# A change to a kernel

A Trainium2 kernel in Tile. Each change is traced through the code before it is run; then its result is given, and at the end why.

## The inputs

From the reference program:

~~~python
D_MODEL = 1024
BATCH = 1
SEQ = 1024
DEPTH = 1
DEC_BATCH = 1
DEC_SEQ = 2048
PAST_LEN = 128
GRID_W = 64
N_MEM = 256
HEAD_DIM = 64
N_HEADS = 8
N_KV_HEADS = 2
ATTN_W = N_HEADS * HEAD_DIM
KV_W = N_KV_HEADS * HEAD_DIM
POOL_W = 256
POOL_WINDOWS = (2, 4, 8, 16)
POOL_GROUP = POOL_W // len(POOL_WINDOWS)
N_XHEADS = 4
XATTN_W = N_XHEADS * HEAD_DIM
MIX_W = POOL_W + ATTN_W + XATTN_W
IN_W = 2 * POOL_W + 2 * ATTN_W + 2 * KV_W + 2 * XATTN_W
Q_BLOCK = 128
ROPE_THETA = 10000.0
ROPE_PAIRS = HEAD_DIM // 4
EPS = 1e-6
kernel_name = "hybrid_pool_gqa_memory_encoder"
SPLITS = [int(i) for i in np.cumsum([POOL_W, POOL_W, ATTN_W, KV_W, KV_W, ATTN_W, XATTN_W])]
_drawn_inputs = setup_inputs
def setup_inputs(seed: int = 0) -> dict:
    key = jax.random.key(seed)
    ks = jax.random.split(key, 16)
    f32 = jnp.float32
    def gain(k, shape):
        return 1.0 + 0.02 * jax.random.normal(k, shape, f32)
    return {
        "x_prompt": jax.random.normal(ks[0], (BATCH, SEQ, D_MODEL), f32),
        "x_sample": jax.random.normal(ks[1], (DEC_BATCH, DEC_SEQ, D_MODEL), f32),
        "mem_prompt": jax.random.normal(ks[2], (BATCH, N_MEM, D_MODEL), f32),
        "mem_sample": jax.random.normal(ks[3], (DEC_BATCH, N_MEM, D_MODEL), f32),
        "norm_pre": gain(ks[4], (DEPTH, D_MODEL)),
        "norm_post": gain(ks[5], (DEPTH, D_MODEL)),
        "w_in": jax.random.normal(ks[6], (DEPTH, D_MODEL, IN_W), f32) * D_MODEL ** -0.5,
        "pool_w": jax.random.normal(ks[7], (DEPTH, len(POOL_WINDOWS), POOL_GROUP, POOL_GROUP), f32) * POOL_GROUP ** -0.5,
        "pool_scale": 1.0 + 0.1 * jax.random.normal(ks[8], (DEPTH, POOL_W), f32),
        "q_norm": gain(ks[9], (DEPTH, HEAD_DIM)),
        "k_norm": gain(ks[10], (DEPTH, HEAD_DIM)),
        "mem_norm": gain(ks[11], (DEPTH, D_MODEL)),
        "w_mem_kv": jax.random.normal(ks[12], (DEPTH, D_MODEL, 2 * XATTN_W), f32) * D_MODEL ** -0.5,
        "w_out": jax.random.normal(ks[13], (DEPTH, MIX_W, D_MODEL), f32) * MIX_W ** -0.5,
    }
def setup_inputs(seed=0):
    import zlib
    import numpy as np
    out = dict(_drawn_inputs(seed))
    spreads = {}
    factors = {'norm_pre': 2.757, 'norm_post': 3.824, 'q_norm': 8.0, 'k_norm': 8.0, 'mem_norm': 8.0}
    for name, (base, spread) in spreads.items():
        noise = np.random.default_rng([zlib.crc32(name.encode()), seed]).standard_normal(out[name].shape)
        drawn = base * np.exp(spread * noise) if base else spread * noise
        out[name] = __import__('jax').numpy.asarray(drawn.astype(out[name].dtype))
    for name, factor in factors.items():
        out[name] = (out[name] * factor).astype(out[name].dtype)
    return out
~~~

## The kernel

This version passes the check below. Parts that the changes do not touch are left out, as marked.

~~~python
from contextlib import ExitStack
import concourse.bass as bass
import concourse.tile as tile
from concourse import mybir
from concourse.masks import make_identity
F32 = mybir.dt.float32
F32R = mybir.dt.float32r
AF = mybir.ActivationFunctionType
ALU = mybir.AluOpType
AX = mybir.AxisListType
PSUM = bass.MemoryType.PSUM
DRAM = bass.MemoryType.DRAM
D = 1024
NC = D // 128
EPS = 1e-6
NMEM = 256
SEQS = (("prompt", 1024), ("sample", 2048))
WINDOWS = (2, 4, 8, 16)
def encoder(ctx, tc, I, O):
    nc = tc.nc
    dram = ctx.enter_context(tc.tile_pool(name="scratch", bufs=1, space=DRAM))
    def scratch(name, shape):
        return dram.tile(shape, F32, name=name, tag=name)
    blocks = [(s, b) for s, (_, T) in enumerate(SEQS) for b in range(T // 512)]
    DQ = {}
    DQX = {}
    DG = {}
# ... lines 28 to 32 left out
        for kind in range(4):
            DG[s, b, kind] = scratch(f"dg{s}_{b}_{kind}", [128, 4, 2, 128])
    DP = [scratch(f"dp{s}", [128, 2, T]) for s, (_, T) in enumerate(SEQS)]
    DK = [scratch(f"dk{s}", [2, 3, 64, T]) for s, (_, T) in enumerate(SEQS)]
    DV = [scratch(f"dv{s}", [2, 128, T // 128, 64]) for s, (_, T) in enumerate(SEQS)]
    DKM = scratch("dkm", [2, 2, 64, 2, 2, NMEM])
    DVM = [scratch(f"dvm{s}", [128, 2, 4, 64]) for s in range(2)]
    const = ctx.enter_context(tc.tile_pool(name="const", bufs=1))
    ident = const.tile([128, 128], F32, name="ident")
    make_identity(nc, ident)
    mhalf = const.tile([128, 8], F32, name="mhalf")
    nc.vector.memset(mhalf, -0.5)
    def rsqrt(pool, ss, n, count, tag):
        r = pool.tile([128, n], F32, name="rs", tag=tag)
        nc.vector.tensor_scalar(out=r, in0=ss, scalar1=1.0 / count, scalar2=EPS,
                                op0=ALU.mult, op1=ALU.add)
        nc.gpsimd.tensor_tensor(out=r, in0=r, in1=mhalf[:, 0:n], op=ALU.pow)
        return r
    def split(hi, lo, src):
        nc.scalar.copy(out=hi, in_=src)
        nc.vector.tensor_tensor(out=lo, in0=src, in1=hi.bitcast(F32), op=ALU.subtract)
    KH, DH, DL, V = [], [], [], []
    K2, lanes32, rows64 = [], [], []
    def open_early():
        for kind in range(2):
            KH.append(early.tile([128, 2048], F32R, name=f"KH{kind}"))
        DH.append(early.tile([128, 2048], F32R, name="DH0"))
        DL.append(early.tile([128, 2048], F32R, name="DL0"))
        K2.append(early.tile([128, 2, 2, NMEM], F32R, name="K2"))
        lanes32.extend(early.tile([128, 32], F32, name=f"top{n}") for n in range(2))
        rows64.extend(early.tile([128, 512], F32R, name=f"rows{n}") for n in range(2))
        for t in lanes32:
            nc.vector.memset(t, 0.0)
        for t in rows64:
            nc.vector.memset(t.bitcast(F32), 0.0)
    has_K, has_V = set(), set()
    def load_K(s, kind, tiles, which):
        if (s, kind, which) in has_K:
            return
        has_K.add((s, kind, which))
        if kind == 2:
            nc.sync.dma_start(out=K2[0].bitcast(F32), in_=DKM[s].rearrange("j d c x m -> (j d) c x m"))
            return
        for h in range(2):
            for a in range(0, SEQS[s][1], 1024):
                nc.sync.dma_start(out=tiles[kind][64 * h:64 * h + 64, a:a + 1024].bitcast(F32),
                                  in_=DK[s][kind][which, :, a:a + 1024])
    def load_V(s, kind):
        has_V.add((s, kind))
        if kind == 2:
            nc.sync.dma_start(out=V[2], in_=DVM[s])
            return
        for a in range(0, SEQS[s][1] // 128, 8):
            nc.sync.dma_start(out=V[kind][:, a:a + 8], in_=DV[s][kind][:, a:a + 8])
    raws = {}
    def load_w_out(c):
        raws[c] = dbl.tile([128, D], F32, name="raw", tag=("y", "xr")[c % 2], bufs=1)
        nc.sync.dma_start(out=raws[c], in_=I["w_out"][0, 128 * c:128 * c + 128])
    def split_w_out(c):
        raw = raws.pop(c)
        nc.scalar.copy(out=wo_hi[:, c], in_=raw)
        nc.gpsimd.tensor_tensor(out=wo_lo[:, c], in0=raw, in1=wo_hi[:, c].bitcast(F32), op=ALU.subtract)
    def load_npost():
        nc.sync.dma_start(out=npost, in_=I["norm_post"].broadcast_to([128, D]))
    def lanes_to_rows(t, name):
        r = early.tile([128, 32], F32, name="rows32", tag=f"r{name}", bufs=2)
        nc.vector.transpose(out=r, in_=t)
        return r
    BASE = (2, 4, 6)
    class Group:
        def __init__(self, n, s, p, kind):
            self.n, self.s, self.p, self.kind = n, s, p, kind
            T = SEQS[s][1]
            self.chunks = 2 if kind == 2 else T // 128
            self.parts = 1 if kind == 2 else T // 512
            self.pieces = [(0, j) for j in range(2)] if kind == 2 else \
                [(a, lane) for a in range(self.parts) for lane in range(4)]
            self.P, self.S = {}, {}
        def load(self):
            s, p, kind = self.s, self.p, self.kind
            load_K(s, kind, KH, 0)
            self.q = early.tile([128, 2, 512], F32R, name="q", tag="q", bufs=4)
            src = DQX[s, p // 2][p % 2].rearrange("j d x c q -> (j d) x (c q)") if kind == 2 else \
                DQ[s, p, kind].rearrange("j d x t i q -> (j d) x (t i q)")
            nc.sync.dma_start(out=self.q.bitcast(F32), in_=src)
            self.top = lanes32[self.n % 2]
            self.rows = rows64[self.n % 2]
            if self.parts > 1:
                self.nb = early.tile([128, self.parts, 8], F32, name="nb", tag="nb", bufs=2)
        def load_late(self):
            s, p, kind = self.s, self.p, self.kind
            if (s, kind) not in has_V:
                load_V(s, kind)
            self.gate = dbl.tile([128, 2, 2, 128], F32, name="gate", tag="gate", bufs=4)
            g = DG[s, p // 2, 1 + kind][:, 2 * p % 4:2 * p % 4 + 2]
            if kind < 2:
                nc.sync.dma_start(out=self.gate, in_=g)
                return
            for i in range(2):
                nc.sync.dma_start(out=self.gate[:, i], in_=g[:, :, i])
        def largest(self, n):
            a, lane = self.pieces[n]
            S = psn.tile([128, 1024], F32, name="N", tag="N")
            if self.kind == 2:
                for x in range(2):
                    for j in range(2):
                        h = slice(64 * j, 64 * j + 64)
                        nc.tensor.matmul(S[:, 512 * j + 256 * x:512 * j + 256 * x + 256],
                                         lhsT=self.q[h, 0, 256 * lane + 128 * x:256 * lane + 128 * x + 128],
                                         rhs=K2[0][h, lane, 0], start=True, stop=True)
                S = S.rearrange("p (j x k) -> p j x k", j=2, x=2)
                out = self.top[:, 0:8].rearrange("p (j i x) -> p j i x", j=2, i=2)[:, :, lane]
            else:
                for j in range(2):
                    h = slice(64 * j, 64 * j + 64)
                    nc.tensor.matmul(S[:, 512 * j:512 * j + 512],
                                     lhsT=self.q[h, 0, 128 * lane:128 * lane + 128],
                                     rhs=KH[self.kind][h, 512 * a:512 * a + 512], start=True, stop=True)
                S = S.rearrange("p (j k) -> p j k", j=2)
                out = self.nb[:, a].rearrange("p (j i) -> p j i", j=2)[:, :, lane]
            nc.vector.tensor_reduce(out=out, in_=S, axis=AX.X, op=ALU.max, negate=True)
            if n == len(self.pieces) - 1:
                self.shift()
        def shift(self):
            if self.parts > 1:
                nc.vector.tensor_reduce(out=self.top[:, 0:8], in_=self.nb.rearrange("p a i -> p i a"),
                                        axis=AX.X, op=ALU.min)
                load_K(self.s, self.kind, DH, 1)
                load_K(self.s, self.kind, DL, 2)
            r = lanes_to_rows(self.top, "top")
            for j in range(2):
                row = self.rows[64 * j:64 * j + 1].rearrange("o (i b r) -> o i b r", b=4, r=32)
                for b in range(4):
                    nc.sync.dma_start(out=row[:, :, b].bitcast(F32), in_=r[32 * b + 4 * j:32 * b + 4 * j + 4])
        def weights(self, k):
            self.P[k] = dbl.tile([128, 2, 512], F32, name="P", tag="P", bufs=PBUFS)
            halves = [(slice(64 * j, 64 * j + 64), 512 * j) for j in range(2)]
            keys = slice(128 * k, 128 * k + 128)
            if k < 2:
                self.S[k] = pss.tile([128, 1024], F32, name="S", tag="S")
                for h, at in halves:
                    nc.tensor.matmul(self.S[k][:, at:at + 512], lhsT=ones_r[h], rhs=self.rows[h],
                                     start=True, stop=False, skip_group_check=True)
            S = self.S[k % 2]
            for n, (kx, qx) in enumerate(((0, 0), (0, 1), (1, 0))):
                for i in range(2 if self.kind == 2 else 1):
                    x, w = (256 * i, 256) if self.kind == 2 else (0, 512)
                    for h, at in halves:
                        K = K2[0][h, i, kx, keys] if self.kind == 2 else (DH, DL)[kx][self.kind][h, keys]
                        nc.tensor.matmul(S[:, at + x:at + x + w], lhsT=K, rhs=self.q[h, qx, x:x + w],
                                         start=False, stop=n == 2, skip_group_check=True)
            nc.scalar.activation(out=self.P[k].rearrange("p j q -> p (j q)"), in_=S, func=AF.Exp)
        def sums(self, k):
            if k == 0:
                return
            if k == 1:
                self.z = dbl.tile([128, 2, 512], F32, name="z", tag="z")
            flat = "p j q -> p (j q)"
            z, P = self.z.rearrange(flat), self.P[k].rearrange(flat)
            a = self.P[0].rearrange(flat) if k == 1 else z
            cut = CUT[self.s]
            if cut:
                nc.gpsimd.tensor_tensor(out=z[:, :cut], in0=a[:, :cut], in1=P[:, :cut], op=ALU.add)
            nc.vector.tensor_tensor(out=z[:, cut:], in0=a[:, cut:], in1=P[:, cut:], op=ALU.add)
        def values(self, ks):
            if ks[0] == 0:
                self.acc = psa.tile([128, 512], F32, name="acc", tag="acc")
            for k in ks:
                P = self.P.pop(k)
                for i in range(2 if self.kind == 2 else 1):
                    x = slice(256 * i, 256 * i + 256) if self.kind == 2 else slice(0, 512)
                    for j in range(2):
                        v = V[2][:, k, 2 * i + j] if self.kind == 2 else V[self.kind][:, k]
                        nc.tensor.matmul(self.acc[64 * j:64 * j + 64, x], lhsT=v, rhs=P[:, j, x],
                                         start=(k, i) == (0, 0), stop=k == self.chunks - 1,
                                         skip_group_check=True)
        def totals(self):
            self.zt = psa.tile([128, 512], F32, name="acc", tag="acc")
            for q in range(4):
                nc.tensor.matmul(self.zt[32 * q:32 * q + 32, 0:256], lhsT=ones,
                                 rhs=self.z[:, q // 2, 256 * (q % 2):256 * (q % 2) + 256],
                                 start=True, stop=True)
        def take(self):
            self.o = self.gate.rearrange("p i t q -> p (i t q)")
            nc.vector.tensor_tensor(out=self.o, in0=self.acc, in1=self.o, op=ALU.mult)
        def inverse(self):
            r = dbl.tile([128, 8, 32], F32, name="rz", tag="rz", bufs=1)
            nc.vector.transpose(out=r.rearrange("p b r -> p (b r)"), in_=self.zt[:, 0:256])
            one = dbl.tile([128, 8], F32, name="ro", tag="ro", bufs=1)
            nc.vector.reciprocal(out=one, in_=r[:, :, 0])
            nc.vector.tensor_copy(out=r, in_=one.unsqueeze(2).broadcast_to([128, 8, 32]))
            self.gz = dbl.tile([128, 512], F32, name="gz", tag="gz")
            back = self.gz[:, 0:256]
            nc.vector.transpose(out=back, in_=r.rearrange("p b r -> p (b r)"))
            rows = dram.tile([4, 256], F32, name="rows", tag="rows", bufs=4)
            nc.sync.dma_start(out=rows, in_=back[0:128:32])
            for j in range(2):
                src = rows[2 * j:2 * j + 2].rearrange("l q -> (l q)").unsqueeze(0)
                nc.sync.dma_start(out=self.gz[64 * j:64 * j + 64], in_=src.broadcast_to([64, 512]))
        def mix_out(self, slot, pair):
            store_mix(slot, pair, BASE[self.kind], self.o, self.gz,
                      "p (t c q) -> p c t q" if self.kind < 2 else "p (c t q) -> p c t q")
    def store_mix(slot, pair, c, a, b, v="p (c t q) -> p c t q"):
        a, b = a.rearrange(v, c=2, t=2), b.rearrange(v, c=2, t=2)
        e = nc.vector if pair.last else nc.gpsimd
        e.tensor_tensor(out=a, in0=a, in1=b, op=ALU.mult)
        def high():
            nc.scalar.copy(out=pair.parts()[0][:, c:c + 2], in_=a)
        def low():
            hi, lo = [m[:, c:c + 2] for m in pair.parts()]
            e.tensor_tensor(out=lo, in0=a, in1=hi.bitcast(F32), op=ALU.subtract)
        free = max(slot, pair.free)
        at(free + 0.4, high)
        at(free + 0.6, low)
    class Pair:
        def __init__(self, s, p):
            self.s, self.p = s, p
            self.last = (s, p) == (0, SEQS[0][1] // 256 - 1)
            self.mix = None
        def load_pool(self):
            s, p = self.s, self.p
            t = 2 * p % 4
            self.g = own.tile([128, 2, 2, 128], F32, name="pg", tag="pg")
            self.u = own.tile([128, 2, 256], F32, name="pu", tag="pu")
            for c in range(2):
                nc.sync.dma_start(out=self.g[:, c], in_=DG[s, p // 2, 0][:, t:t + 2, c])
            nc.sync.dma_start(out=self.u, in_=DP[s][:, :, 256 * p:256 * p + 256])
        def parts(self):
            if self.mix is None:
                self.mix = [own.tile([128, NC, 2, 128], F32R, name="mix", tag=f"mix{hl}") for hl in range(2)]
            return self.mix
        def pool(self, slot):
            store_mix(slot, self, 0, self.u.rearrange("p c q -> p (c q)"),
                      self.g.rearrange("p c t q -> p (c t q)"))
        def todo(self):
            tiles = [Output(self, x) for x in range(2)]
            order = (0, 1, 2, 3, 6, 7, 4, 5)
            if self.last:
                return [(o, h, c, c == order[0], c == order[-1]) for cs in (order[:6], order[6:])
                        for o in tiles for h in range(2) for c in cs]
            out = []
            for o in tiles:
                for h in range(2):
                    out += [(o, h, c, c == order[0], c == order[-1]) for c in order]
            return out
    class Output:
        def __init__(self, pair, x):
            self.pair, self.x, self.last = pair, x, pair.last
            self.s, self.t = pair.s, 2 * pair.p + x
            self.both = None
        def start(self):
            s, t = self.s, self.t
            tag = dict(tag="P", bufs=PBUFS) if self.last else dict(tag="xr", bufs=1)
            self.xr = dbl.tile([128, D], F32, name="xr", **tag)
            nc.sync.dma_start(out=self.xr, in_=I[("x_prompt", "x_sample")[s]][0, 128 * t:128 * t + 128])
            tag = dict(tag="P", bufs=PBUFS) if self.last else dict(tag="y", bufs=1)
            self.y = dbl.tile([128, D], F32, name="y", **tag)
            self.ss = dbl.tile([128, 2], F32, name="ssy", tag="ssy")
        def piece(self, h, c, first, final):
            if self.last:
                if self.both is None:
                    self.start()
                    self.both = pss.tile([128, 1024], F32, name="S", tag="S")
                ps = self.both[:, 512 * h:512 * h + 512]
            else:
                if first:
                    self.ps = pso.tile([128, 512], F32, name="py", tag="py")
                ps = self.ps
            mh, ml = [m[:, c, self.x] for m in self.pair.mix]
            cols = slice(512 * h, 512 * h + 512)
            nc.tensor.matmul(ps, lhsT=mh, rhs=wo_hi[:, c, cols], start=first, stop=False)
            nc.tensor.matmul(ps, lhsT=mh, rhs=wo_lo[:, c, cols], start=False, stop=False)
            nc.tensor.matmul(ps, lhsT=ml, rhs=wo_hi[:, c, cols], start=False, stop=final)
        def half_out(self, h):
            if not self.last:
                if h == 0:
                    self.start()
                nc.scalar.copy(out=self.y[:, 512 * h:512 * h + 512], in_=self.ps)
        def square(self, h):
            junk = own.tile([128, 512], mybir.dt.bfloat16, name="junk2", tag="junk2")
            src = self.both if self.last else self.y
            nc.scalar.activation(out=junk, in_=src[:, 512 * h:512 * h + 512], func=AF.Square,
                                 accum_out=self.ss[:, h:h + 1])
        def norm(self):
            s1 = dbl.tile([128, 1], F32, name="s1", tag="s1")
            nc.vector.tensor_tensor(out=s1, in0=self.ss[:, 0:1], in1=self.ss[:, 1:2], op=ALU.add)
            self.r = rsqrt(dbl, s1, 1, D, "rsy")
        def out(self):
            s, t, x, y = self.s, self.t, self.xr, self.y
            n = 2 if self.last else 1
            for h in range(n):
                c = slice(D // n * h, D // n * h + D // n)
                nc.vector.scalar_tensor_tensor(out=y[:, c], in0=(self.both if self.last else y)[:, c],
                                               scalar=self.r[:, 0:1], in1=npost[:, c],
                                               op0=ALU.mult, op1=ALU.mult)
                (nc.vector if h else nc.gpsimd).tensor_tensor(out=x[:, c], in0=x[:, c], in1=y[:, c], op=ALU.add)
                nc.sync.dma_start(out=O[("y_prompt", "y_sample")[s]][0, 128 * t:128 * t + 128, c],
                                  in_=x[:, c])
    CUT = (0, 512)
    HOLD = (12, 21)
    LEAD, PBUFS = 1, 5
    pairs = [Pair(s, p) for s in (1, 0) for p in range(SEQS[s][1] // 256)]
    groups = []
    for pair in pairs:
        kinds = (2, 0, 1) if pair is pairs[0] else (0, 2, 1)
        pair.groups = [Group(len(groups) + n, pair.s, pair.p, kind) for n, kind in enumerate(kinds)]
        groups += pair.groups
    turns = [(g, k) for g in groups for k in range(0, g.chunks, 2)]
    later = {}
    def at(turn, f, *args):
        later.setdefault(round(turn, 2), []).append((f, args))
    def due(turn):
        for f, args in later.pop(round(turn, 2), ()):
            f(*args)
    first = {}
    for n, (g, k) in enumerate(turns):
        first.setdefault(g, n)
    fill, until = [], [0]
    def open_fill(pair, turn):
        fill.extend(pair.todo())
        n = pairs.index(pair) + 1
        until[0] = first[pairs[n].groups[0]] + HOLD[pairs[n].s] if n < len(pairs) else turn
    for pair in pairs:
        ends = [first[g] + g.chunks // 2 - 1 for g in pair.groups]
        at(min(ends), pair.load_pool)
        pair.free = 6 if pair is pairs[0] else first[pair.groups[0]] + HOLD[pair.s]
        at(min(ends) + 2, pair.pool, min(ends) + 2)
        for g in pair.groups:
            wait = first[g] + g.chunks // 2 + 2
            at(wait + 0.6, g.mix_out, wait + 1, pair)
        at(max(max(ends) + 5, pair.free + 1), open_fill, pair, max(max(ends) + 5, pair.free + 1))
    value_runs, sums_at = {}, {}
    for g in groups:
        n, c = first[g], g.chunks // 2
        at(n + 0.2, g.load_late)
        for k in range(c):
            value_runs[n + k + 1] = g, [2 * k, 2 * k + 1]
        at(n + c + 0.6, g.take)
        sums_at[n + c + 1] = g
    for c in range(NC):
        at(2 + c, load_w_out, c)
        at(3 + c + 0.6, split_w_out, c)
    at(4 + NC, load_npost)
    looks, n = {}, len(turns)
    left = {g: list(range(len(g.pieces))) for g in groups}
    while any(left.values()):
        n -= 1
        for _ in range(2):
            able = [g for g in groups if left[g] and first[g] - LEAD > n]
            if able:
                looks.setdefault(n, []).insert(0, (able[0], left[able[0]].pop()))
    ahead = [x for n in sorted(looks) if n < 0 for x in looks[n]]
    loads = {}
    for n in looks:
        for g, k in looks[n]:
            if k == 0:
                loads.setdefault(max(n - 2, -1), []).append(g)
    def look(turn):
        if looks.get(turn):
            g, n = looks[turn].pop(0)
            g.largest(n)
    order = {mybir.EngineType.PE, mybir.EngineType.Activation, mybir.EngineType.DVE,
             mybir.EngineType.Pool}
    def look_ahead():
        if ahead:
            g, n = ahead.pop(0)
            g.largest(n)
    with ExitStack() as p1:
        one = p1.enter_context(tc.tile_pool(name="p1one", bufs=1))
        two = p1.enter_context(tc.tile_pool(name="p1two", bufs=2))
        big = p1.enter_context(tc.tile_pool(name="p1big", bufs=2))
        front = ExitStack()
        fone = front.enter_context(tc.tile_pool(name="p1fone", bufs=1, side="right"))
        ftwo = front.enter_context(tc.tile_pool(name="p1ftwo", bufs=2, side="right"))
        heads, heads2 = ExitStack(), ExitStack()
        pst = heads.enter_context(tc.tile_pool(name="pst", bufs=2, space=PSUM, side="right"))
        psz = p1.enter_context(tc.tile_pool(name="psz", bufs=4, space=PSUM))
        SB = [("mem", 0, 1, 0)] + [("tok", s, 2, 2 * i) for s, (_, T) in enumerate(SEQS)
                                   for i in range(T // 1024)]
        def rows(sb, blk, i):
            kind, s, _, b0 = SB[sb]
            if kind == "mem":
                return I[("mem_prompt", "mem_sample")[i // 2]][0, 128 * (i % 2):128 * (i % 2) + 128]
            t = 512 * (b0 + blk) + 128 * i
            return I[("x_prompt", "x_sample")[s]][0, t:t + 128]
        gains = {}
        def hT_block(sb, blk):
            kind = SB[sb][0]
            hi = big.tile([128, NC, 512], F32R, name="hT_hi", tag="hT_hi")
            lo = big.tile([128, NC, 512], F32R, name="hT_lo", tag="hT_lo")
            for i in range(4):
                x = ftwo.tile([128, D], F32, name="x", tag="x", bufs=4)
                nc.sync.dma_start(out=x, in_=rows(sb, blk, i))
                if kind not in gains:
                    gains[kind] = fone.tile([128, D], F32, name="gain", tag="gain")
                    src = I["mem_norm" if kind == "mem" else "norm_pre"]
                    nc.sync.dma_start(out=gains[kind], in_=src.broadcast_to([128, D]))
                junk = fone.tile([128, D], mybir.dt.bfloat16, name="junk", tag="junk")
                ss = ftwo.tile([128, 1], F32, name="ss", tag="ss")
                nc.scalar.activation(out=junk, in_=x, func=AF.Square, accum_out=ss)
                r = rsqrt(ftwo, ss, 1, D, "rsx")
                nc.vector.scalar_tensor_tensor(out=x, in0=x, scalar=r[:, 0:1], in1=gains[kind],
                                               op0=ALU.mult, op1=ALU.mult)
                for half in range(2):
                    pt = pst.tile([128, 4, 128], F32, name="pt", tag="pt")
                    for c in range(4):
                        cc = 4 * half + c
                        nc.tensor.transpose(out=pt[:, c], in_=x[:, 128 * cc:128 * cc + 128],
                                            identity=ident)
                    cs = slice(4 * half, 4 * half + 4)
                    split(hi[:, cs, 128 * i:128 * i + 128], lo[:, cs, 128 * i:128 * i + 128], pt)
            return hi, lo
        def weights(src, pieces, cuts=1):
            n = sum(w for _, w in pieces)
            raw = big.tile([128, NC, 384], F32, name="wraw", tag="wraw", bufs=1)
            hi = big.tile([128, NC, 384], F32R, name="w_hi", tag="w_hi")
            lo = big.tile([128, NC, 384], F32R, name="w_lo", tag="w_lo")
            for q in range(cuts):
                cs, at = slice(NC // cuts * q, NC // cuts * (q + 1)), 0
                for start, w in pieces:
                    cols = src[:, start:start + w].rearrange("(c p) f -> p c f", p=128)
                    nc.sync.dma_start(out=raw[:, cs, at:at + w], in_=cols[:, cs])
                    at += w
                split(hi[:, cs, 0:n], lo[:, cs, 0:n], raw[:, cs, 0:n])
            return hi, lo
        def product(ps, terms, beside=lambda: None):
            n = len(terms)
            for c, (sh, sl, mh, ml) in enumerate(terms):
                nc.tensor.matmul(ps, lhsT=sh, rhs=mh, start=c == 0, stop=False)
                nc.tensor.matmul(ps, lhsT=sh, rhs=ml, start=False, stop=False)
                nc.tensor.matmul(ps, lhsT=sl, rhs=mh, start=False, stop=c == n - 1)
                if c % 2:
                    beside()
        def natural(hT, w, i, col, width):
            ps = psz.tile([128, 512], F32, name="pz", tag="pz")
            tk = slice(128 * i, 128 * i + 128)
            product(ps[:, 0:width], [(hT[0][:, c, tk], hT[1][:, c, tk],
                                      w[0][:, c, col:col + width], w[1][:, c, col:col + width])
                                     for c in range(NC)])
            return ps[:, 0:width]
        def transposed(hT, w, col, *beside):
            ps = psz.tile([128, 512], F32, name="pz", tag="pz")
            f = slice(col, col + 128)
            product(ps, [(w[0][:, c, f], w[1][:, c, f], hT[0][:, c], hT[1][:, c]) for c in range(NC)], *beside)
            return ps
        NTT = SEQS[1][1] // 128
        def rope_tables():
            out = []
            raw = [ftwo.tile([128, NTT, 64], F32, name="ropec", tag="ropec", bufs=1),
                   ftwo.tile([128, NTT, 64], F32, name="ropes", tag="ropes", bufs=1)]
            for r, key in zip(raw, ("rope_c", "rope_s")):
                nc.sync.dma_start(out=r, in_=I[key])
            for key in ("k_norm", "q_norm"):
                g = fone.tile([128, 2, 64], F32, name="hg", tag="hg" + key)
# ... lines 487 to 495 left out
                for j in range(2):
                    if key == "q_norm":
                        t = raw[j]
                    else:
                        t = fone.tile([128, NTT, 64], F32, name="ropek", tag=f"ropek{j}")
# ... lines 501 to 506 left out
        def norm_rope(ps, parts, tt):
            n = sum(h for h, _ in parts)
            w = 64 * n
            z = ftwo.tile([128, 384], F32, name="z", tag="z")
            sq = ftwo.tile([128, 384], F32, name="sq", tag="sq")
            t1 = ftwo.tile([128, 384], F32, name="t1", tag="t1")
            nc.scalar.copy(out=z[:, 0:w], in_=ps[:, 0:w])
            nc.scalar.activation(out=sq[:, 0:w], in_=ps[:, 0:w], func=AF.Square)
            ss = ftwo.tile([128, 6], F32, name="ssh", tag="ssh")
# ... lines 516 to 540 left out
        steps = [fone.tile([128, 128], F32, name=f"kprev{n}") for n in range(2)]
        def heads_transposed(src, npair, keys=None):
            pt = pst.tile([128, 4, 128], F32, name="ptq", tag="ptq")
            for c in range(npair):
                nc.tensor.transpose(out=pt[:, c], in_=src[:, 128 * c:128 * c + 128], identity=ident)
            o = ftwo.tile([128, 2, 3, 128], F32R, name="qst", tag="qst")
            split(o[:, 0, 0:npair], o[:, 1, 0:npair], pt[:, 0:npair])
            if keys is not None:
                old = steps[keys % 2]
                d = pt[:, 1]
                if keys > 1:
                    d = ftwo.tile([128, 128], F32, name="kstep", tag="kstep")
# ... lines 553 to 556 left out
        def store_heads(o, c, dst, j):
            nc.sync.dma_start(out=dst, in_=o[64 * j:64 * j + 64, :, c].bitcast(F32))
        def group_n0(s, b, hT, w):
            for i in range(4):
                tt = 4 * b + i
                ps = natural(hT, w, i, 0, 384)
                o = heads_transposed(norm_rope(ps, [(6, rope["q"])], tt), 3)
                for j in range(2):
                    nc.sync.dma_start(
                        out=DQ[s, tt // 2, 0][j, :, :, tt % 2],
                        in_=o[64 * j:64 * j + 64, :, 0:2].bitcast(F32))
                    store_heads(o, 2, DQ[s, tt // 2, 1][j, :, :, tt % 2, 0], j)
        def group_n1(s, b, hT, w):
            if not rope:
                rope.update(zip("qk", rope_tables()))
            for i in range(4):
                tt = 4 * b + i
                ps = natural(hT, w, i, 0, 384)
                vst = ftwo.tile([128, 2, 64], F32, name="vst", tag="vst")
# ... lines 576 to 583 left out
        poolw = one.tile([128, 2, 128], F32, name="poolw")
        pscale = one.tile([128, 2], F32, name="pscale")
        invw = one.tile([128, 2], F32, name="invw")
        edge = one.tile([128, 2, 16], F32, name="edge")
        def pool_constants():
            nc.vector.memset(poolw, 0.0)
            nc.sync.dma_start(out=edge, in_=I["pool_edge"])
            for g in range(4):
                p = slice(64 * (g % 2), 64 * (g % 2) + 64)
                nc.sync.dma_start(out=poolw[p, g // 2, 64 * (g % 2):64 * (g % 2) + 64],
                                  in_=I["pool_w"][0, g])
                nc.vector.memset(invw[p, g // 2:g // 2 + 1], 1.0 / WINDOWS[g])
            nc.sync.dma_start(out=pscale, in_=I["pool_scale"][0].rearrange("(c p) -> p c", p=128))
        pool_state = {}
        def pool_chunk(s, b, c, ps):
            if not pool_state:
                pool_constants()
            T = SEQS[s][1]
            first, last = b == 0, 512 * (b + 1) == T
            L = 512 + 32
            u = two.tile([128, L], F32, name="u", tag=f"u{c}")
# ... lines 605 to 613 left out
            s2 = one.tile([128, L], F32, name="s2", tag="s2")
            s4 = one.tile([128, L], F32, name="s4", tag="s4")
            sm = one.tile([128, L], F32, name="sm", tag="sm")
            def add(out, a, sh, lo, hi, rows_):
                nc.gpsimd.tensor_tensor(out=out[rows_, lo:hi], in0=a[rows_, lo - sh[0]:hi - sh[0]],
                                        in1=a[rows_, lo + sh[1]:hi + sh[1]], op=ALU.add)
# ... lines 620 to 641 left out
            while at < hi:
                n = min(512, hi - at)
                pm = pst.tile([128, 512], F32, name="pm", tag="ptq")
# ... lines 645 to 651 left out
        def gate_chunk(s, b, kind, c, ps):
            g = big.tile([128, 512], F32, name="gst", tag="gst")
            nc.scalar.activation(out=g, in_=ps, func=AF.Silu)
            nc.sync.dma_start(out=DG[s, b, kind][:, :, c],
                              in_=g.rearrange("p (i t) -> p i t", t=128))
        def qx_chunk(s, b, c, ps):
            o = big.tile([128, 2, 512], F32R, name="qxst", tag="qxst", bufs=1)
            split(o[:, 0], o[:, 1], ps)
            for j in range(2):
                for hl in range(2):
                    nc.sync.dma_start(
                        out=DQX[s, b][:, j, :, hl, c].rearrange("p d q -> d p q"),
                        in_=o[64 * j:64 * j + 64, hl].rearrange("d (p q) -> d p q", p=2).bitcast(F32))
        CH = [(0, pool_chunk, (0,)), (128, pool_chunk, (1,)),
# ... lines 666 to 669 left out
        def chunks_group(chunks):
            def run(s, b, hT, w, *beside):
                for k, (_, f, args) in enumerate(chunks):
                    f(s, b, *args, transposed(hT, w, 128 * k, *beside))
            pieces = []
            for col, _, _ in chunks:
                if pieces and pieces[-1][0] + pieces[-1][1] == col:
                    pieces[-1] = (pieces[-1][0], pieces[-1][1] + 128)
                else:
                    pieces.append((col, 128))
            return pieces, run
        w_in = I["w_in"][0]
        w_mem = I["w_mem_kv"][0]
# ... lines 683 to 685 left out
        def mem_k(s, b, hT, w):
            for c in range(2):
                ps = transposed(hT, w, 128 * c)
                o = big.tile([128, 2, 512], F32R, name="qxst", tag="qxst", bufs=1)
                nc.vector.tensor_scalar(out=ps, in0=ps, scalar1=0.125, scalar2=None, op0=ALU.mult)
                split(o[:, 0], o[:, 1], ps)
                for j in range(2):
                    for hl in range(2):
                        nc.sync.dma_start(
                            out=DKM[:, j, :, c, hl].rearrange("s d m -> d s m"),
                            in_=o[64 * j:64 * j + 64, hl].rearrange("d (s m) -> d s m", s=2).bitcast(F32))
        def mem_v(s, b, hT, w):
            for i in range(4):
                ps = natural(hT, w, i, 0, 256).rearrange("p (h d) -> p h d", d=64)
                vst = ftwo.tile([128, 4, 64], F32, name="vmst", tag="vmst", bufs=1)
                nc.scalar.copy(out=vst, in_=ps)
                nc.sync.dma_start(out=DVM[i // 2][:, i % 2], in_=vst)
        mem_groups = [(w_mem, [(256, 256)], mem_v), (w_mem, [(0, 256)], mem_k)]
        def groups_of(sb):
            return mem_groups if SB[sb][0] == "mem" else tok_groups
        def first_weights(sb):
            src, pieces, _ = groups_of(sb)[0]
            return weights(src, pieces, cuts=2 if sb == 0 else 1)
        cur = [hT_block(0, 0)]
        nxt_w = first_weights(0)
        rope = {}
        early = psn = None
        for sb, (kind, s, nb, b0) in enumerate(SB):
            groups = groups_of(sb)
            nxt = []
            for gi, (src, pieces, run) in enumerate(groups):
                w = nxt_w
                if gi + 1 < len(groups):
                    nxt_w = weights(groups[gi + 1][0], groups[gi + 1][1])
                elif sb + 1 < len(SB):
                    nxt_w = first_weights(sb + 1)
                final = gi + 1 == len(groups)
                last = sb + 1 == len(SB)
                if last and gi == 3:
                    front.close()
                    early = ctx.enter_context(tc.tile_pool(name="early", bufs=1, side="right", reuse_waits="tile"))
                    open_early()
                    for g in loads.pop(-1):
                        g.load()
                if last and gi == 3:
                    heads.close()
                    psn = heads2.enter_context(tc.tile_pool(name="psn", bufs=2, space=PSUM, side="right", reuse_waits="tile"))
                for blk in range(nb):
                    if kind == "mem" and gi == 0 and blk == 0:
                        nxt.append(hT_block(sb + 1, 0))
                    if last and final:
                        with tc.manual_schedule(engines={mybir.EngineType.PE}):
                            run(s, b0 + blk, cur[blk], w, look_ahead)
                    else:
                        run(s, b0 + blk, cur[blk], w)
                    if final and sb + 1 < len(SB) and len(nxt) < SB[sb + 1][2]:
                        nxt.append(hT_block(sb + 1, len(nxt)))
            cur = nxt
    heads2.close()
    def pool(name, bufs, space=bass.MemoryType.SB):
        return ctx.enter_context(tc.tile_pool(name=name, bufs=bufs, space=space, reuse_waits="tile"))
    own = pool("p2one", 1)
    dbl = pool("p2two", 2)
    psn = pool("psn2", 1, PSUM)
    pss = pool("pss", 2, PSUM)
    psa = pool("psa", 1, PSUM)
    pso = pool("pso", 1, PSUM)
    ones = own.tile([128, 32], F32, name="ones")
    nc.vector.memset(ones, 1.0)
    ones_r = own.tile([128, 128], F32R, name="ones_r")
    nc.vector.memset(ones_r.bitcast(F32), 1.0)
    DH.append(own.tile([128, 2048], F32R, name="DH1"))
    DL.append(own.tile([128, 2048], F32R, name="DL1"))
    V += [own.tile([128, 16, 64], F32, name=f"V{kind}") for kind in range(2)]
    V.append(own.tile([128, 2, 4, 64], F32, name="V2"))
    wo_hi = own.tile([128, NC, D], F32R, name="wo_hi")
    wo_lo = own.tile([128, NC, D], F32R, name="wo_lo")
    npost = own.tile([128, D], F32, name="npost")
    def project(turn):
        n = -(-len(fill) // max(1, until[0] - turn)) if fill else 0
        for _ in range(n):
            out, h, c, start, final = fill.pop(0)
            out.piece(h, c, start, final)
            if final:
                if h == 0 and not out.last:
                    for m in sorted(later):
                        for x in [x for x in later[m] if x[0].__name__ in ("square", "norm", "out")]:
                            later[m].remove(x)
                            x[0](*x[1])
                out.half_out(h)
                at(turn + 0.6, out.square, h)
                if h == 1:
                    at(turn + 1, out.norm)
                    at(turn + 1.6, out.out)
                yield
        yield
    with tc.manual_schedule(engines=order):
        turn = 0
        while turn < len(turns) or later or fill:
            g, k = turns[turn] if turn < len(turns) else (None, 0)
            before, kb = turns[turn - 1] if 0 < turn <= len(turns) else (None, 0)
            for x in loads.get(turn, ()):
                x.load()
            due(turn)
            look(turn)
            if before:
                before.sums(kb + 1)
            due(turn + 0.2)
            if g:
                g.weights(k)
                g.weights(k + 1)
            look(turn)
            if turn in sums_at:
                sums_at[turn].totals()
                sums_at[turn].inverse()
            if g:
                g.sums(k)
            due(turn + 0.4)
            pieces = project(turn)
            if turn in sums_at or (fill and until[0] > turn):
                next(pieces)
            if turn in value_runs:
                h, ks = value_runs[turn]
                h.values(ks)
            for _ in pieces:
                pass
            due(turn + 0.6)
            turn += 1
_INS = ("x_prompt", "x_sample", "mem_prompt", "mem_sample", "norm_pre", "norm_post", "w_in", "pool_w",
        "pool_scale", "q_norm", "k_norm", "mem_norm", "w_mem_kv", "w_out")
def _shape_constants():
    import numpy as np
    T = SEQS[1][1]
    freqs = np.power(np.float32(10000.0), -np.arange(16, dtype=np.float32) / np.float32(16))
    t = np.arange(T)
    row = (t // 64).astype(np.float32)[:, None] * freqs
    col = (t % 64).astype(np.float32)[:, None] * freqs
    c = np.concatenate([np.cos(row), np.cos(row), np.cos(col), np.cos(col)], axis=1)
    s = np.concatenate([-np.sin(row), np.sin(row), -np.sin(col), np.sin(col)], axis=1)
    edge = np.ones((128, 2, 16), np.float32)
    for g, w in enumerate(WINDOWS):
        p = slice(64 * (g % 2), 64 * (g % 2) + 64)
        for i in range(8):
            edge[p, g // 2, i] = w / (i + w - w // 2 - max(0, i - w // 2))
            e = i - 8
            edge[p, g // 2, 8 + i] = w / (min(0, e + w - w // 2) - (e - w // 2))
    c, s = [np.ascontiguousarray(x.astype(np.float32).reshape(T // 128, 128, 64).transpose(1, 0, 2))
            for x in (c, s)]
    return {"rope_c": c, "rope_s": s, "pool_edge": edge}
def kernel(**inputs):
    import numpy as np
# ... lines 837 to 841 left out
    I = {n: nc.dram_tensor(n, a.shape, mybir.dt.from_np(a.dtype), kind="ExternalInput").ap()
         for n, a in arrays.items()}
    O = {"y_" + n: nc.dram_tensor("y_" + n, (1, T, D), F32, kind="ExternalOutput").ap() for n, T in SEQS}
    with tile.TileContext(nc, schedule_with_timeline_sim=True) as tc, ExitStack() as ctx:
        encoder(ctx, tc, I, O)
    r = run_bass_kernel_spmd(nc, [arrays], core_ids=[0])
    return tuple(r.results[0]["y_" + n] for n, _ in SEQS)
~~~

## The check

Each version is built for the chip and then run in the instruction-level simulator with its race detector on. The run must end, and the outputs must be finite and agree with the reference within bounds. A version can fail by a data race, a semaphore race, a deadlock, NaN or inf, wrong values, a read of memory that it has not written, or a refusal by the build. The simulator fills memory that was never written with NaN and refuses most reads of bytes that still belong to an earlier tile. Tile gives a tile its slot at its first write; tiles of one tag take their slots in the order in which the code first writes them, while other ready work may be reordered; a deadlock over slots is found when the kernel is built. The race detector takes semaphore waits and drains, with what follows from them, as order. Queue order serves between TensorE's matmuls and transposes, except in the row-tile case below; on another engine it does not order a compute instruction's write after an earlier compute instruction's read, whatever the distance. It also counts as data races, when nothing orders them, two engines on one PSUM bank and 32-partition quadrant, reads included; two matmuls from different row tiles of one tiling mode into one bank and quadrant; and two Pool instructions in which different Q7 cores both read or both write the same 16 partitions, the cores being counted from each operand's start partition. A wait on an engine's compute instruction covers its earlier compute instructions. Most reads of SBUF or PSUM bytes last written under another tensor's name are refused, padding included.

## Change 1, to the kernel above

~~~diff
--- before.py
+++ after.py
@@ -198,7 +198,7 @@
             if ks[0] == 0:
                 self.acc = psa.tile([128, 512], F32, name="acc", tag="acc")
             for k in ks:
-                P = self.P.pop(k)
+                P = self.P[k]
                 for i in range(2 if self.kind == 2 else 1):
                     x = slice(256 * i, 256 * i + 256) if self.kind == 2 else slice(0, 512)
                     for j in range(2):
@@ -207,7 +207,8 @@
                                          start=(k, i) == (0, 0), stop=k == self.chunks - 1,
                                          skip_group_check=True)
         def totals(self):
-            self.zt = psa.tile([128, 512], F32, name="acc", tag="acc")
+            self.zt = pso.tile([128, 512], F32, name="py", tag="py") if self.kind == 2 else \
+                psa.tile([128, 512], F32, name="acc", tag="acc")
             for q in range(4):
                 nc.tensor.matmul(self.zt[32 * q:32 * q + 32, 0:256], lhsT=ones,
                                  rhs=self.z[:, q // 2, 256 * (q % 2):256 * (q % 2) + 256],
@@ -215,9 +216,11 @@
         def take(self):
             self.o = self.gate.rearrange("p i t q -> p (i t q)")
             nc.vector.tensor_tensor(out=self.o, in0=self.acc, in1=self.o, op=ALU.mult)
+        def turned(self):
+            self.r = dbl.tile([128, 8, 32], F32, name="rz", tag="rz", bufs=1)
+            nc.vector.transpose(out=self.r.rearrange("p b r -> p (b r)"), in_=self.zt[:, 0:256])
         def inverse(self):
-            r = dbl.tile([128, 8, 32], F32, name="rz", tag="rz", bufs=1)
-            nc.vector.transpose(out=r.rearrange("p b r -> p (b r)"), in_=self.zt[:, 0:256])
+            r = self.r
             one = dbl.tile([128, 8], F32, name="ro", tag="ro", bufs=1)
             nc.vector.reciprocal(out=one, in_=r[:, :, 0])
             nc.vector.tensor_copy(out=r, in_=one.unsqueeze(2).broadcast_to([128, 8, 32]))
@@ -242,8 +245,8 @@
             hi, lo = [m[:, c:c + 2] for m in pair.parts()]
             e.tensor_tensor(out=lo, in0=a, in1=hi.bitcast(F32), op=ALU.subtract)
         free = max(slot, pair.free)
-        at(free + 0.4, high)
-        at(free + 0.6, low)
+        at(free + 0.6, high)
+        at(free + 1, low)
     class Pair:
         def __init__(self, s, p):
             self.s, self.p = s, p
@@ -258,7 +261,9 @@
                 nc.sync.dma_start(out=self.g[:, c], in_=DG[s, p // 2, 0][:, t:t + 2, c])
             nc.sync.dma_start(out=self.u, in_=DP[s][:, :, 256 * p:256 * p + 256])
         def parts(self):
-            if self.mix is None:
+            if self.mix is None and self.last:
+                self.mix = [K[0].rearrange("p (c x q) -> p c x q", c=NC, x=2) for K in (DH, DL)]
+            elif self.mix is None:
                 self.mix = [own.tile([128, NC, 2, 128], F32R, name="mix", tag=f"mix{hl}") for hl in range(2)]
             return self.mix
         def pool(self, slot):
@@ -317,19 +322,18 @@
             s1 = dbl.tile([128, 1], F32, name="s1", tag="s1")
             nc.vector.tensor_tensor(out=s1, in0=self.ss[:, 0:1], in1=self.ss[:, 1:2], op=ALU.add)
             self.r = rsqrt(dbl, s1, 1, D, "rsy")
-        def out(self):
+        def out(self, h):
             s, t, x, y = self.s, self.t, self.xr, self.y
-            n = 2 if self.last else 1
-            for h in range(n):
-                c = slice(D // n * h, D // n * h + D // n)
-                nc.vector.scalar_tensor_tensor(out=y[:, c], in0=(self.both if self.last else y)[:, c],
-                                               scalar=self.r[:, 0:1], in1=npost[:, c],
-                                               op0=ALU.mult, op1=ALU.mult)
-                (nc.vector if h else nc.gpsimd).tensor_tensor(out=x[:, c], in0=x[:, c], in1=y[:, c], op=ALU.add)
-                nc.sync.dma_start(out=O[("y_prompt", "y_sample")[s]][0, 128 * t:128 * t + 128, c],
-                                  in_=x[:, c])
+            c = slice(512 * h, 512 * h + 512)
+            nc.vector.scalar_tensor_tensor(out=y[:, c], in0=(self.both if self.last else y)[:, c],
+                                           scalar=self.r[:, 0:1], in1=npost[:, c],
+                                           op0=ALU.mult, op1=ALU.mult)
+            e = nc.vector if h and self.last else nc.gpsimd
+            e.tensor_tensor(out=x[:, c], in0=x[:, c], in1=y[:, c], op=ALU.add)
+            nc.sync.dma_start(out=O[("y_prompt", "y_sample")[s]][0, 128 * t:128 * t + 128, c],
+                              in_=x[:, c])
     CUT = (0, 512)
-    HOLD = (12, 21)
+    HOLD, PIECES = (13, 21), (8, 4)
     LEAD, PBUFS = 1, 5
     pairs = [Pair(s, p) for s in (1, 0) for p in range(SEQS[s][1] // 256)]
     groups = []
@@ -347,32 +351,34 @@
     first = {}
     for n, (g, k) in enumerate(turns):
         first.setdefault(g, n)
-    fill, until = [], [0]
-    def open_fill(pair, turn):
+    fill = []
+    def open_fill(pair):
         fill.extend(pair.todo())
-        n = pairs.index(pair) + 1
-        until[0] = first[pairs[n].groups[0]] + HOLD[pairs[n].s] if n < len(pairs) else turn
     for pair in pairs:
         ends = [first[g] + g.chunks // 2 - 1 for g in pair.groups]
-        at(min(ends), pair.load_pool)
-        pair.free = 6 if pair is pairs[0] else first[pair.groups[0]] + HOLD[pair.s]
-        at(min(ends) + 2, pair.pool, min(ends) + 2)
+        begin = first[pair.groups[0]]
+        at(begin + 5.2, pair.load_pool)
+        pair.free = begin + (6 if pair.last else HOLD[pair.s])
+        at(begin + 7, pair.pool, begin + 7)
         for g in pair.groups:
             wait = first[g] + g.chunks // 2 + 2
             at(wait + 0.6, g.mix_out, wait + 1, pair)
-        at(max(max(ends) + 5, pair.free + 1), open_fill, pair, max(max(ends) + 5, pair.free + 1))
+        at(max(ends) + (3 if pair.last else 7), open_fill, pair)
     value_runs, sums_at = {}, {}
     for g in groups:
         n, c = first[g], g.chunks // 2
-        at(n + 0.2, g.load_late)
-        for k in range(c):
-            value_runs[n + k + 1] = g, [2 * k, 2 * k + 1]
-        at(n + c + 0.6, g.take)
-        sums_at[n + c + 1] = g
+        at(n + (1.2 if g.kind == 2 else 0.2), g.load_late)
+        for k in range(0, c, 2):
+            value_runs[n + k + 1] = g, list(range(2 * k, min(2 * k + 4, 2 * c)))
+        end = max(n + c, n + 2)
+        at(end + 0.1, g.take)
+        sums_at[n + c] = g
+        at(n + c + 1.1, g.turned)
+        at(n + c + 1.4, g.inverse)
     for c in range(NC):
-        at(2 + c, load_w_out, c)
-        at(3 + c + 0.6, split_w_out, c)
-    at(4 + NC, load_npost)
+        at(2 + 2 * c, load_w_out, c)
+        at(3 + 2 * c + 0.4, split_w_out, c)
+    at(4 + 2 * NC, load_npost)
     looks, n = {}, len(turns)
     left = {g: list(range(len(g.pieces))) for g in groups}
     while any(left.values()):
@@ -386,7 +392,7 @@
     for n in looks:
         for g, k in looks[n]:
             if k == 0:
-                loads.setdefault(max(n - 2, -1), []).append(g)
+                loads.setdefault(max(n - 3, -1), []).append(g)
     def look(turn):
         if looks.get(turn):
             g, n = looks[turn].pop(0)
@@ -762,8 +768,9 @@
     wo_lo = own.tile([128, NC, D], F32R, name="wo_lo")
     npost = own.tile([128, D], F32, name="npost")
     def project(turn):
-        n = -(-len(fill) // max(1, until[0] - turn)) if fill else 0
-        for _ in range(n):
+        if turn in value_runs or not fill:
+            return
+        for _ in range(PIECES[turns[turn][0].s] if turn < len(turns) else 8):
             out, h, c, start, final = fill.pop(0)
             out.piece(h, c, start, final)
             if final:
@@ -775,10 +782,10 @@
                 out.half_out(h)
                 at(turn + 0.6, out.square, h)
                 if h == 1:
-                    at(turn + 1, out.norm)
-                    at(turn + 1.6, out.out)
-                yield
-        yield
+                    at(turn + 1.2, out.norm)
+                    at(turn + 1.4, out.out, 0)
+                    at(turn + 2.4, out.out, 1)
+                break
     with tc.manual_schedule(engines=order):
         turn = 0
         while turn < len(turns) or later or fill:
@@ -788,6 +795,7 @@
                 x.load()
             due(turn)
             look(turn)
+            due(turn + 0.1)
             if before:
                 before.sums(kb + 1)
             due(turn + 0.2)
@@ -795,20 +803,15 @@
                 g.weights(k)
                 g.weights(k + 1)
             look(turn)
-            if turn in sums_at:
-                sums_at[turn].totals()
-                sums_at[turn].inverse()
             if g:
                 g.sums(k)
             due(turn + 0.4)
-            pieces = project(turn)
-            if turn in sums_at or (fill and until[0] > turn):
-                next(pieces)
+            project(turn)
             if turn in value_runs:
                 h, ks = value_runs[turn]
                 h.values(ks)
-            for _ in pieces:
-                pass
+            if turn in sums_at:
+                sums_at[turn].totals()
             due(turn + 0.6)
             turn += 1
 _INS = ("x_prompt", "x_sample", "mem_prompt", "mem_sample", "norm_pre", "norm_post", "w_in", "pool_w",
~~~

### Trace

1. The hunks, in order.
- `values`: reads `self.P[k]` without popping.
- `totals`: kind 2 takes its `zt` from `pso`, tag `py` (1 buf); the others keep `psa`/`acc`.
- `turned`: new, holds the transpose into `rz`; `inverse` continues from `self.r`.
- `store_mix`: high at free+0.6, low at free+1.
- `parts`: the last pair uses `DH[0]`, `DL[0]` as mix.
- `out(h)`: one 512-column half per call.
- `HOLD=(13,21)`, `PIECES=(8,4)`; new times for load_pool, pool and open_fill.
- Values run four chunks at once on alternate turns; take, sums, turned and inverse are moved; w_out is loaded every second turn; group loads come at n-3.
- `project` is no generator and skips value turns; the main loop gains `due(turn + 0.1)`.

2. Turn map. Sample pairs begin at B=0,17,...,119: kind 0 at B..B+7, kind 2 at B+8, kind 1 at B+9..B+16 (pair 0: kind 2 at 0, kind 0 at 1, kind 1 at 9). Prompt pairs begin at 136,145,154,163 with 4+1+4 turns; 172 turns in all. Value turns are B+1,3,5,7,9,10,12,14,16, and for prompt b+1,3,5,6,8. No key of `value_runs` or `sums_at` is used twice.

3. Does the missing pop matter? `sums(2k+3)` comes one turn after the values that read P[2k..2k+3], so the entry must survive; it does. Slots: at turn n+k+1 four P tiles are live. At n+k+2 P[2k+4] takes the fifth slot and P[2k+5] needs P[2k], whose readers (`values` and `sums`) are already emitted. Across groups, kind 2's two tiles and kind 1's first two make four. Five slots suffice.

4. `acc`, one slot. Kind 0: last values B+7, take B+8.1, totals at the end of B+8, turned B+9.1, kind 2 values late in B+9. Kind 2: take is at `max(n+c, n+2)`+0.1 = B+10.1, before kind 1's values in B+10. Kind 1: values B+16, take B+17.1, totals B+17, turned B+18.1, next values B+18. Each new first write follows the old tile's last read in the code.

5. Can `py` be requested for `zt` while an output half is open? PE order would then deadlock. Pair B's fill opens at B+23; free turns are B+23,25,28,30,32,34,36,38, with 4 of a half's 8 items each. Half 0 ends at B+25; kind 2 totals are at B+26, turned at B+27.1, and the next piece at B+28. At the change of sequence, pair 6 fills 125,127,130,132,134 with 20 items, then turn 136 takes the remaining four and stops at `break`, and 138 takes the last half. Totals at 141 meet no open half. Pair 7: 143,145,147,149, totals 150. Pair 8: 152..158, totals 159. Pair 9: 161..167, totals 168, turned 169.1. Pair 10: 170,172,173,174. No half straddles a totals, and no pop meets an empty list.

6. Mix slots, one per tag. Pair B's first high is at B+21.6; the previous pair's last pieces are issued in turn B+21, before `due(turn + 0.6)`. Low ends at B+22, fill opens at B+23. Pair 7: high 140.6 against last reads 138. Prompt: 149.6, 158.6, 167.6 against reads ending 149, 158, 167; opens at 151, 160, 169 follow the lows at 150, 159, 168.

7. Last pair on `DH[0]`/`DL[0]`. The shape 2048 = 8*2*128 matches. Kind 0 of that pair reads them as keys in turns 163..166; the first mix write is at 170.6. Kind 1 uses `DH[1]`, kind 2 `K2`, and `has_K` stops any reload. The dtype stays F32R and the tensor name is the same. Writers before readers: pool and kind 0 are low at 171, kind 2 at 172, kind 1 high 175.6 and low 176. Fill opens at 174, but turn 174 finishes pair 10 and breaks. The 24 items with c in 0,1,2,3,6,7 fill 175..177; c=4,5 are first read in 178. All eight columns are written before the read.

8. Gates, 4 slots: loads at B+0.2, B+9.2, B+9.2, held until low at B+22; the next pair's first at B+17.2 is the fourth, and its others come at B+26.2. Prompt is tighter: pair 8's later two at 141.2 follow pair 7's low at 141; 150.2 follows 150; 159.2 follows 159; 168.2 follows 168. Kind 2's gate at n+1.2 precedes its take at n+2.1, and its V load precedes the values of n+1. Pool tiles: load_pool at B+5.2 follows the previous low at B+5; prompt 141.2 follows 141, and so on.

9. q, 4 slots, with loads a turn earlier. Sample loads: kind 0 at B-12, kind 1 at B-4, kind 2 at B+3, next kind 0 at B+5: exactly four live at B+5. At 135: groups 23,24,26,25. At 137: 24,26,25,27. At 144 and 146 four again. Does an early prompt load overwrite keys in use? KH[0] is loaded at 128 and last read for sample at 117; KH[1] at 132 against 126; K2 at 135 against 127. All clear.

10. `rz` has one slot: kind 0 turned 9.1 and inverse 9.4, kind 2 10.1 and 10.4 (plus B); no interleaving. `gz` has two: kind 0 is read at B+10.6, kind 2 is written B+10.4 and read B+11.6.

11. Output tiles `xr`, `y`, one slot. h=1 ends at B+30, out calls at 31.4 and 32.4, next start at B+34. Prompt: 145 gives 146.4 and 147.4, and `due(147.4)` precedes project(147). At 173 the pending `out(1)` of 174.4 is flushed by the name search before `half_out` calls `start`. w_out staging ends with the split at 17.4, before the first start at 25. The last pair's xr/y need four of the five P slots.

12. Every scheduled fraction (0, 0.1, 0.2, 0.4, 0.6) has a `due`, and no `at` names a passed time, so `later` empties. New operands: DVE transpose from `py` reads columns 0:256, all written by the four totals matmuls; Pool adds in `out` use SBUF only. The Trainium skill's PSUM page ("PSUM — Partial Sum Buffer") warns of two engines on one bank and quadrant; every such pair here is on one tile or on a reused slot, which the generated waits order.

13. Lines left out are not touched by the diff. The riskiest access is kind 2's `zt` in `py`; the `break` at a final piece and the skip `if turn in value_runs` keep the slot closed at each totals. The next riskiest, mix in `DH[0]`, is closed by the high at 170.6 after key reads at 166. No fault was found; the forecast is a pass.

Verdict before the run: it passes the check (chance of passing: 88 in 100).

### Result

The version passed the check.

## Why change 1 passed

A near version deadlocked:

~~~text
DeadlockException: Deadlock detected!
Tile pu_12987 (needed by I-12990, InstDMACopy from kernel.py::262) is waiting for a slot of tag 'pu' (without tag= or offset=, a tile's tag is its name) of pool 'p2one' (bufs=1); all of that tag's slots are held by pu_12331.
Tile gate_13055 (needed by I-13056, InstDMACopy from kernel.py::132) is waiting for a slot of tag 'gate' (without tag= or offset=, a tile's tag is its name) of pool 'p2two' (bufs=4); all of that tag's slots are held by gate_11994, gate_12385, gate_12457, gate_12815.
[cut]
~~~

From that version to this one:

~~~diff
--- before.py
+++ after.py
@@ -357,7 +357,8 @@
     for pair in pairs:
         ends = [first[g] + g.chunks // 2 - 1 for g in pair.groups]
-        at(min(ends), pair.load_pool)
-        pair.free = first[pair.groups[0]] + (6 if pair.last else HOLD[pair.s])
-        at(min(ends) + 2, pair.pool, min(ends) + 2)
+        begin = first[pair.groups[0]]
+        at(begin + 5.2, pair.load_pool)
+        pair.free = begin + (6 if pair.last else HOLD[pair.s])
+        at(begin + 7, pair.pool, begin + 7)
         for g in pair.groups:
             wait = first[g] + g.chunks // 2 + 2
@@ -367,5 +368,5 @@
     for g in groups:
         n, c = first[g], g.chunks // 2
-        at(n + 0.2, g.load_late)
+        at(n + (1.2 if g.kind == 2 else 0.2), g.load_late)
         for k in range(0, c, 2):
             value_runs[n + k + 1] = g, list(range(2 * k, min(2 * k + 4, 2 * c)))
~~~

The easiest place to break was the change into the prompt pairs, where `low` now runs at `at(free + 1, low)`. The sample pair that begins at 119 has `free` 140, so its lows come at 141. They last read its `pu` tile and its three gates.

In the near version the pair that begins at 136 loads `pu` at `min(ends)`, 139, and calls `pair.pool` at 141. That entry was registered during setup, so it precedes the lows that `store_mix` later appends to the same turn. Pool, in manual order, meets the multiply of the new `pu` before the old `low`. The multiply needs the load, the load needs the slot, and the slot needs `low`. The message names `pu` and four held `gate` tiles; that this is the pair meant is likely. The kind 2 gate was asked for at 140.2, also before 141, probably only stuck behind the same lows.

Here `at(begin + 5.2, pair.load_pool)` gives 141.2, `at(begin + 7, pair.pool, begin + 7)` gives 143, and the kind 2 gate moves to 141.2, all after 141. The later prompt pairs repeat this: lows at 150, 159 and 168, loads at 150.2, 159.2 and 168.2. The kernel before the change had `at(free + 0.6, low)`, 140.6, ahead of its `pool` at 141. The rule comes from the code's order and the message.

On a chip. No chip run of this version is shown, and a pass in the simulator leaves that open.

The trace in hindsight. Step 8 decided it: "141.2 follow pair 7's low at 141", with the `pu` load placed the same way. It did not mention the order of entries within one turn, which made the near version fail, and step 13 ranked `py` as riskiest instead.

Step 2 is false for the first pair: "Value turns are B+1,3,5,7,9,10,12,14,16" should be 1,2,4,6,8,10,12,14,16. Step 4's "take B+8.1" for kind 0 is 9.1 there. Step 8's "loads at B+0.2, B+9.2, B+9.2" are 1.2, 1.2 and 9.2 there. Step 4's kind 2 values and take, given as B+9 and B+10.1, are at 1 and 2.1 there. Step 9's sample load turns miss that pair as well: its three groups all load at -1. Step 10's kind 0 and kind 2 times miss that pair too. None of these alters a slot conclusion. The pass settles the doubts on `py`, `acc`, `q` and `DH[0]` in the build and the simulator only.

To carry over. When a change delays the last reader of a one-slot tile under manual scheduling, compare that turn with the next tile's load and first use, and for equal turns check which entry was appended to the list first.
